# A change to a kernel

A Trainium2 kernel in raw Bass. Each change is traced through the code before it is run; then its result is given, and at the end why.

## The inputs

From the reference program:

~~~python
D_MODEL = 1024
BATCH = 1
SEQ = 512
DEPTH = 2
SWA_Q_HEADS = 8
SWA_KV_HEADS = 2
SWA_HEAD_DIM = 64
WINDOW = 128
ROT_DIM = SWA_HEAD_DIM // 4
ROPE_THETA = 500000.0
GDN_HEADS = 4
GDN_HEAD_DIM = 128
CONV_K = 4
GDN_CHUNK = 64
RET_HEADS = 4
RET_QK_DIM = 256
RET_V_DIM = 512
RET_CHUNK = 128
XPOS_THETA = 10000.0
N_GROUPS = 4
EXPERTS_PER_GROUP = 8
N_EXPERTS = N_GROUPS * EXPERTS_PER_GROUP
TOP_K = 2
D_EXPERT = 512
MOE_BLOCK = 128
EPS = 1e-6
SWA_Q_W = SWA_Q_HEADS * SWA_HEAD_DIM
SWA_KV_W = SWA_KV_HEADS * SWA_HEAD_DIM
GDN_W = GDN_HEADS * GDN_HEAD_DIM
EVEN_SPLITS = (SWA_Q_W, SWA_KV_W, SWA_KV_W, 3 * GDN_W, GDN_W, GDN_HEADS, GDN_HEADS)
EVEN_IN = SWA_Q_W + 2 * SWA_KV_W + 4 * GDN_W + 2 * GDN_HEADS
EVEN_MIX = SWA_Q_W + GDN_W
RET_QK_W = RET_HEADS * RET_QK_DIM
RET_V_W = RET_HEADS * RET_V_DIM
ODD_SPLITS = (RET_QK_W, RET_QK_W, RET_V_W, RET_V_W)
ODD_IN = 2 * RET_QK_W + 2 * RET_V_W
ODD_MIX = RET_V_W
kernel_name = 'hybrid_swa_gdn_retention_hmoe'
def setup_inputs(seed: int = 0) -> dict:
    key = jax.random.key(seed)
    ks = jax.random.split(key, 24)
    f32 = jnp.float32
    n_even = (DEPTH + 1) // 2
    n_odd = DEPTH // 2
    def normal(k, shape, scale):
        return jax.random.normal(k, shape, f32) * scale
    def gain(k, shape):
        return 1.0 + 0.02 * jax.random.normal(k, shape, f32)
    dt = jnp.exp(jax.random.uniform(ks[5], (n_even, GDN_HEADS), f32, np.log(1e-3), np.log(1e-1)))
    return {
        'x': normal(ks[0], (BATCH, SEQ, D_MODEL), 1.0),
        'ln_mix_even': gain(ks[1], (n_even, D_MODEL)),
        'w_in_even': normal(ks[2], (n_even, D_MODEL, EVEN_IN), D_MODEL ** -0.5),
        'conv_w_even': normal(ks[3], (n_even, CONV_K, 3 * GDN_W), CONV_K ** -0.5),
        'a_log_even': jnp.log(jax.random.uniform(ks[4], (n_even, GDN_HEADS), f32, 1.0, 16.0)),
        'dt_bias_even': dt + jnp.log(-jnp.expm1(-dt)),
        'q_gain_even': gain(ks[6], (n_even, SWA_HEAD_DIM)),
        'k_gain_even': gain(ks[7], (n_even, SWA_HEAD_DIM)),
        'sinks_even': normal(ks[8], (n_even, SWA_Q_HEADS), 1.0),
        'gdn_gain_even': gain(ks[9], (n_even, GDN_HEAD_DIM)),
        'w_out_even': normal(ks[10], (n_even, EVEN_MIX, D_MODEL), EVEN_MIX ** -0.5),
        'ln_mix_odd': gain(ks[11], (n_odd, D_MODEL)),
        'w_in_odd': normal(ks[12], (n_odd, D_MODEL, ODD_IN), D_MODEL ** -0.5),
        'w_out_odd': normal(ks[13], (n_odd, ODD_MIX, D_MODEL), ODD_MIX ** -0.5),
        'ln_ffn': gain(ks[14], (DEPTH, D_MODEL)),
        'w_router_group': normal(ks[15], (DEPTH, D_MODEL, N_GROUPS), D_MODEL ** -0.5),
        'b_router_group': normal(ks[16], (DEPTH, N_GROUPS), 0.01),
        'w_router_expert': normal(ks[17], (DEPTH, D_MODEL, N_EXPERTS), D_MODEL ** -0.5),
        'b_router_expert': normal(ks[18], (DEPTH, N_EXPERTS), 0.01),
        'w_gate': normal(ks[19], (DEPTH, N_EXPERTS, D_MODEL, D_EXPERT), D_MODEL ** -0.5),
        'w_up': normal(ks[20], (DEPTH, N_EXPERTS, D_MODEL, D_EXPERT), D_MODEL ** -0.5),
        'w_down': normal(ks[21], (DEPTH, N_EXPERTS, D_EXPERT, D_MODEL), D_EXPERT ** -0.5),
    }
def setup_inputs(seed=0):
    import zlib
    import numpy as np
    out = dict(_drawn_inputs(seed))
    spreads = {}
    factors = {'k_gain_even': 2.751}
    for name, (base, spread) in spreads.items():
        noise = np.random.default_rng([zlib.crc32(name.encode()), seed]).standard_normal(out[name].shape)
        drawn = base * np.exp(spread * noise) if base else spread * noise
        out[name] = jnp.asarray(drawn.astype(out[name].dtype))
    for name, factor in factors.items():
        out[name] = (out[name] * factor).astype(out[name].dtype)
    return out
~~~

## The kernel

This version passes the check below. Parts that the changes do not touch are left out, as marked.

~~~python
from contextlib import ExitStack
import numpy as np
import concourse.bass as bass
from concourse import mybir
F32 = mybir.dt.float32
F32R = mybir.dt.float32r
I32 = mybir.dt.int32
ALU = mybir.AluOpType
ACT = mybir.ActivationFunctionType
AX = mybir.AxisListType.X
P = 128
D = 1024
SEQ = 512
NT = SEQ // P
KT = D // P
EPS = 1e-6
BIG = 1e30
RING = 6
SLOT = 4096
# ... lines 20 to 24 left out
RH, RQ, RV = 4, 256, 512
NG, EPG, NE, DE = 4, 8, 32, 512
SLOTS = 64
NR = NG + NE
def constants():
    i = np.arange(P)
    same = (i[:, None] // CH) == (i[None, :] // CH)
    even = {
        "ident": np.eye(P),
        "ones": np.ones((P, P)),
        "before": i[:, None] < i[None, :],
        "cum": same & (i[:, None] <= i[None, :]),
        "chunk": same,
        "later": np.where(i[:, None] > i[None, :], BIG, 0.0),
    }
    r, c = i[:, None] % HB, np.arange(HB)[None, :]
    even["diag"] = r == c
    for lv in range(LEVELS - 1):
        b = 1 << lv
        even[f"level{lv}"] = (r // (2 * b) == c // (2 * b)) & ((r // b) % 2 == 1) & ((c // b) % 2 == 0)
    q, k = i[:, None], np.arange(2 * P)[None, :] - P
    even["window"] = np.where((q - k >= 0) & (q - k < P), 0.0, -BIG)
    half = ADH // 8
    inv = (np.float32(1.0) / np.float32(500000.0) ** (np.arange(half, dtype=np.float32) * np.float32(2.0) / np.float32(16))).astype(np.float32)
# ... lines 49 to 55 stand in the diff
    ang = (np.arange(SEQ, dtype=np.float32)[None, :] * freq[:, None]).astype(np.float32).astype(np.float64)
    odd["xcos"], odd["xsin"] = np.cos(ang), np.sin(ang)
    lg = np.log(1.0 - 2.0 ** (-5.0 - np.arange(RH)))
    kscale = RQ ** -0.5
    for h in range(RH):
        rel = np.arange(SEQ)[None, :] - i[:, None]
        odd[f"decay{h}"] = np.where(rel >= 0, np.exp(np.maximum(rel, 0) * lg[h]), 0.0) * kscale
    return even, odd
def columns(tables):
    at, n = {}, 0
    for name, a in tables.items():
        at[name] = (n, n + a.shape[1])
        n += a.shape[1]
    return at, n
def program(nc, x, ln_mix_even, w_in_even, conv_w_even, a_log_even, dt_bias_even, q_gain_even, k_gain_even,
# ... lines 71 to 78 left out
    with ctx:
        def sb(name, shape, dt=F32):
            return ctx.enter_context(nc.sbuf_tensor(name, shape, dt))
        def sem(name):
            return ctx.enter_context(nc.semaphore(name))
        def sb_twin(name, shape):
            at = -(-nc.sbuf_base // 32) * 32
# ... lines 86 to 88 left out
        X = sb("X", [P, NT, D])
# ... lines 90 to 94 left out
        rstd = sb("rstd", [P, NT])
        mhalf = sb("mhalf", [P, 64])
        WR = sb("WR", [P, KT, NR])
        br = sb("br", [P, NR])
# ... lines 99 to 102 left out
        AU, AU_r = sb_twin("AU", [P, 10 * P])
        PARAMS = 16 * 7
        PB = [ctx.enter_context(nc.psum_tensor(f"bank{i}", [P, 512], F32)) for i in range(8)]
        def const(name):
            a, b = ce[name]
            return CE[:, a:b]
        ident, ones = const("ident"), const("ones")
# ... lines 110 to 175 left out
        w_landed = [sem(f"w_landed{s}") for s in range(RING)]
        ident_in, consts_in, params_in, odd_in, router_in, gcol_in = (sem(s) for s in (
            "ident_in", "consts_in", "params_in", "odd_in", "router_in", "gcol_in"))
        gain_in = [sem(f"gain_in{i}") for i in range(2)]
        mhalf_set = sem("mhalf_set")
        turns = sem("turns")
        resid = sem("resid")
        ss_done, rstd_done, xn_done, tr_done, tr_out_a, tr_out_d = (sem(s) for s in (
            "ss_done", "rstd_done", "xn_done", "tr_done", "tr_out_a", "tr_out_d"))
        act_step, dve_step, pool_step = sem("act_step"), sem("dve_step"), sem("pool_step")
        S = {}
        def sg(name):
            if name not in S:
                S[name] = sem(name)
            return S[name]
        class Steps:
            def __init__(self, eng, s):
                self.eng, self.sem, self.n = eng, s, 0
# ... lines 194 to 201 stand in the diff
        def alone(eng):
            eng.sem_inc(turns, 1)
        R_EVEN, R_MOE0, R_ODD, R_MOE1 = 8, 12, 12 + 32, 12 + 32 + 4
        TR_OUT = (0, 16, 20, 36, 40)
        NORM_BANKS = {0: ((0, 1, 2, 3), (4, 5, 6, 7)), 2: ((6, 7, 4, 5), (6, 7, 4, 5))}
        def x_wait(eng, ph, t):
            if ph == 0:
                eng.wait_ge(sg(f"x_in{t}"), 16)
            else:
                eng.wait_ge(resid, [0, 2 * (t + 1), R_EVEN + t + 1, R_ODD - 8 + 2 * (t + 1)][ph])
# ... lines 212 to 221 left out
        def norm_act_out(act, ph, q):
            if q == 0:
                act.wait_ge(gain_in[ph // 2], 16)
                if ph:
                    act.wait_ge(*moe_wait(0, "y", NE))
            for k in range(KT):
                at, bank, gain = norm_at(ph, q, k)
                act.wait_ge(tr_done, 8 * ph + 4 * q + k // 2 + 1)
                act.activation((HTU if ph else HTU0)[at], bank, ACT.Copy, scale=gain).then_inc(tr_out_a, 1)
        def norm_pool(pool, ph, step, tiles=range(NT)):
            for t in tiles:
                if ph and t == 0:
                    pool.wait_ge(*((xn_done, NT), moe_wait(0, "routed", 1), (sg("r_zs"), NT * RH))[ph - 1])
                pool.wait_ge(ss_done, NT * ph + t + 1)
                step.then(pool.tensor_scalar(rstd[:, t:t + 1], sumsq[:, t:t + 1], 1.0 / D, EPS, ALU.mult, ALU.add))
                pool.tensor_tensor(rstd[:, t:t + 1], rstd[:, t:t + 1], mhalf[:, 0:1], ALU.pow).then_inc(rstd_done, 1)
        def gain_load(eng, i):
            eng.dma_start(gmix[:, i, :], gains[i][0].rearrange("(p k) -> p k", p=P)).then_inc(gain_in[i], 16)
        def norm_dve(dve, t):
            dve.wait_ge(rstd_done, t + 1)
            dve.tensor_scalar(XN[:, t, :], X[:, t, :], rstd[:, t:t + 1], None, ALU.mult).then_inc(xn_done, 1)
        def norm_dve_out(dve, ph, q, ks):
            for k in ks:
                at, bank, gain = norm_at(ph, q, k)
# ... lines 246 to 248 left out
                dve.scalar_tensor_tensor(HT_r[at], bank, gain, (HTU if ph else HTU0)[at].bitcast(F32), ALU.mult, ALU.subtract).then_inc(tr_out_d, 1)
# ... lines 250 to 264 left out
        s_ = Carve(SCR, SCR_N)
# ... lines 266 to 299 left out
        def split_kvq_act(act, i):
            c, up, a = kvq_part(i)
            act.wait_ge(w_landed[c], landed(c))
            act.copy(up[:, a], slot_of(c)[:, a]).then_inc(sg("e_upper"), 1)
        def split_kvq_dve(dve, i):
            c, up, a = kvq_part(i)
            dve.wait_ge(sg("e_upper"), i + 1)
            dve.tensor_tensor(ring_r[:, c, a], slot_of(c)[:, a], up[:, a].bitcast(F32), ALU.subtract).then_inc(sg("kvq_lower"), 1)
        def gdn_part(a, n):
            return a.rearrange("p (k s n) -> p k s n", k=KT, s=4)[:, :, n % 4, :]
        def split_gdn_act(act, n):
# ... lines 311 to 319 left out
            act.copy(gdn_part(WU0, n), gdn_part(slot_of(c), n)).then_inc(sg("e_upper"), 1)
        def split_gdn_lower(eng, n):
# ... lines 322 to 324 left out
            eng.wait_ge(sg("e_upper"), E_GDN + n + 1)
            eng.tensor_tensor(gdn_part(ring_r[:, c % RING, :], n), gdn_part(slot_of(c), n), gdn_part(WU0, n).bitcast(F32), ALU.subtract).then_inc(sg("e_lower"), 1)
        def oute_part(i):
            return c_oute + i // 4, slice(i % 4 * SLOT // 4, (i % 4 + 1) * SLOT // 4)
        def split_oute_act(act, i):
# ... lines 330 to 332 left out
            act.copy(ring_r[:, 4 + i // 4, a], slot_of(c)[:, a]).then_inc(sg("e_upper"), 1)
        def attn_pe(pe):
# ... lines 335 to 352 left out
            pe.matmul(PB[1][:, 0:16], const("chunk"), g_val, start=True, stop=True).then_inc(sg("g_cum"), 1)
# ... lines 354 to 404 left out
        def attn_act(act, step):
            for n in range(8):
                t = n % 4
                act.wait_ge(sg("a_proj"), n + 1)
                if n < 4:
                    act.copy(A1[:, t, 512:776], PB[n][:, 0:264]).then_inc(sg("a_proj_out"), 1)
# ... lines 411 to 427 left out
            for t in range(NT):
                act.wait_ge(sg("a_qt"), t + 1)
                act.copy(qT[:, :, t * P:(t + 1) * P], PB[2 + t % 2][:, :].rearrange("p (j q) -> p j q", j=4)).then_inc(sg("a_qt_out"), 1)
            act.copy(kT, PB[6][:, :]).then_inc(sg("a_qt_out"), 1)
# ... lines 432 to 434 left out
            for t in range(NT):
# ... lines 436 to 448 left out
                for hp in range(4):
                    act.wait_ge(sg("a_pt"), 4 * t + hp + 1)
                    o = PT[:, 2 * hp:2 * hp + 2, w]
                    act.copy(o, PB[4 + hp % 2][:, :].rearrange("p (h n) -> p h n", h=2)[:, :, w]).then_inc(sg("a_pt_out"), 1)
# ... lines 453 to 599 left out
        s_.n = mixed
        areas = dict(scr=s_, ht=Carve(HT[:, :, :].rearrange("p k n -> p (k n)"), KT * SEQ),
                     ring=Carve(ring[:, 2:4, :].rearrange("p a n -> p (a n)"), 2 * SLOT))
        def b512(first="scr"):
# ... lines 604 to 644 left out
        def sq(bank, r, t, n=0):
# ... lines 646 to 986 left out
        def products_dve(dve, h, step):
            H = heads[h]
            table = lambda name: const(name)[:, None, :].to_broadcast([P, NT, HB])
            step.wait()
# ... lines 991 to 995 left out
            step.wait()
            dve.tensor_tensor(H.Cc, H.Ec, table("level0"), ALU.mult).then_inc(sg("d_T"), 1)
            dve.wait_ge(sg("d_T"), nth(h, 0, LEVELS))
            dve.tensor_tensor(H.Tc, table("diag"), H.Cc, ALU.subtract).then_inc(sg("d_Tm"), 1)
# ... lines 1000 to 1009 left out
        def gdn_dve(dve, step):
            bc = lambda name, n=P: const(name)[:, None, :].to_broadcast([P, NT, n])
            sq4 = lambda bank, n=0: t4(bank[:, n * NT * HB:(n + 1) * NT * HB])
            def split_oute(i):
                c, a = oute_part(i)
                dve.wait_ge(sg("e_upper"), E_OUT + i + 1)
                dve.tensor_tensor(ring_r[:, c % RING, a], slot_of(c)[:, a], ring_r[:, 4 + i // 4, a].bitcast(F32), ALU.subtract).then_inc(sg("e_lower"), 1)
# ... lines 1017 to 1019 left out
            def later(h):
                H = heads[h]
                dve.wait_ge(*pair_stage("diff", h))
# ... lines 1023 to 1028 left out
            def rest(h):
# ... lines 1030 to 1042 left out
            def level_out(h, lv):
# ... lines 1044 to 1047 left out
                step.wait()
# ... lines 1049 to 1051 left out
                elif lv == LEVELS - 2:
                    step.then(dve.tensor_tensor(H.TTm[lo, :, lo], H.TTc[lo], b[lo], ALU.subtract))
                    dve.tensor_tensor(H.TTm[hi, :, hi], H.TTc[hi], b[hi], ALU.subtract).then_inc(sg("d_T"), 1)
                else:
                    dve.tensor_tensor(H.TTc, H.TTc if lv else bc("diag", HB), b, ALU.subtract).then_inc(sg("d_T"), 1)
                if 0 < lv < LEVELS - 1:
                    dve.wait_ge(sg("d_Tm"), nth(h, lv - 1, LEVELS - 1))
                    dve.tensor_tensor(H.Tc, H.Tc, sq4(H.B, 1), ALU.subtract).then_inc(sg("d_Tm"), 1)
            def step_out(h, n):
                H = heads[h]
                if n < NT - 1:
                    dve.wait_ge(sg("d_S"), nth(h, n, NT))
                    dve.wait_ge(sg("d_kv_new"), nth(h, n, NT - 1))
                    dve.scalar_tensor_tensor(H.St, H.St, H.eGB[:, n, P - 1:P], H.A[:, GD:2 * GD], ALU.mult, ALU.add).then_inc(sg("d_S"), 1)
            def gated(h):
# ... lines 1067 to 1070 left out
                step.wait()
# ... lines 1072 to 1127 left out
        def raw(l, t):
            a = raw_at[l] + t % 2 * 1024
            return SCR[:, a:a + 1024].rearrange("p (k n) -> p k n", k=KT)
# ... lines 1131 to 1153 left out
        def oute_dve(dve):
# ... lines 1155 to 1157 left out
            for n in range(8):
# ... lines 1159 to 1161 left out
                dve.tensor_tensor(xs, xs, out_bank(n)[:, :], ALU.add).then_inc(resid, 1)
# ... lines 1163 to 1165 left out
        def r32(a):
            return SCR_r[:, s_.n - a.shape[1]:s_.n]
        PAIRS = NE // 2
        s_.n, s_.size = 0, CO_AT
        tg = lambda a: a.rearrange("p (t n) -> p t n", t=NT)
        OH, OHG = tg(r32(s_(NT * P))), tg(s_(NT * P))
        XG, XTt = s_(D), s_(D).rearrange("p (k n) -> p k n", k=KT)
        SIL, HHT = s_(512), s_(512)
        YU, YL = r32(s_(D)), r32(s_(D))
        OTG = [s_(512) for _ in range(2)]
# ... lines 1176 to 1193 stand in the diff
        def route_of(name):
            return next((by for by, stages in ROUTE.items() if name in stages), None)
        def moe_sem(l, name):
            return sg(route_of(name) or (f"m_{name}" if name in PER_LAYER else f"m{l}_{name}"))
        OVER = dict(pe=("v_gat", "v_xt", "v_g0", "v_g1", "v_u0", "v_u1", "v_ht", "v_y0", "v_y1", "v_comb"),
                    act=("v_xg", "v_sil", "v_ht_out", "v_y_upper"),
                    dve=("v_ones", "v_oh", "v_xt_out", "v_hh", "v_y_lower", "v_added"))
        def over_done(l, name):
            return next(sg(f"m{l}_over_{eng}") for eng, stages in OVER.items() if name in stages)
        def over_wait(l, name, n):
            stages = next(x for x in OVER.values() if name in x)
            return over_done(l, name), n * len(stages) + stages.index(name) + 1
        def moe_wait(l, name, value):
# ... lines 1207 to 1217 stand in the diff
                pool.wait_ge(*moe_wait(0, "routed", 1))
            pool.dma_start(WR[:, :, 0:NG], k_rows(w_router_group[l], 0, NG)).then_inc(router_in, 16)
            pool.dma_start(WR[:, :, NG:NR], k_rows(w_router_expert[l], 0, NE)).then_inc(router_in, 16)
            pool.dma_start(br[:, 0:NG], b_router_group[l:l + 1, :].to_broadcast([P, NG])).then_inc(router_in, 16)
            pool.dma_start(br[:, NG:NR], b_router_expert[l:l + 1, :].to_broadcast([P, NE])).then_inc(router_in, 16)
        R_BANK = PB[6]
        def raw_bank(t, kk):
            return PB[2 * (t % 2) + kk]
        def raw_pe(pe, l, t):
            ph = 2 * l + 1
            x_wait(pe, ph, t)
            if t == 0:
                pe.wait_ge(*((sg("r_o_out"), NT * RH) if l else (resid, 2)))
            if t >= 2:
                pe.wait_ge(tr_out_a, TR_OUT[ph] + t - 1)
                pe.wait_ge(tr_out_d, TR_OUT[ph] + t - 1)
            for kk in range(2):
# ... lines 1235 to 1241 stand in the diff
                if l:
# ... lines 1243 to 1251 stand in the diff
            if n == 5:
                logits_pe(pe, l, 0)
            if n == 6:
                raw_pe(pe, l, 1)
            if n == 7:
# ... lines 1257 to 1264 stand in the diff
            eng.wait_ge(tr_done, 8 * ph + 2 * t + kk + 1)
            if t >= 2:
                eng.wait_ge(*moe_wait(l, f"logits{t - 2}", 1))
            return copy(raw(l, t)[:, 4 * kk:4 * kk + 4, :], raw_bank(t, kk)[:, :].rearrange("p (k q) -> p k q", k=4))
# ... lines 1269 to 1272 left out
        def router_act(act, l):
            ph = 2 * l + 1
            act.wait_ge(*((sg("r_tr"), NT * RH) if l else (sg("m_tr"), 8)))
            def upper(t):
                act.wait_ge(rstd_done, NT * ph + t + 1)
                act.activation(by_parity(XNU[:, t, :]), by_pairs(X[:, t, :]), ACT.Copy, scale=rstd[:, t:t + 1]).then_inc(moe_sem(l, "xn_upper"), 1)
            for t in range(NT):
# ... lines 1280 to 1282 left out
                raw_out(act, act.copy, l, t, 0).then_inc(tr_out_a, 1)
                if t >= 2:
                    upper(t)
        def router_gain(dve, l):
            dve.wait_ge(router_in, 64 * (l + 1))
            dve.wait_ge(gcol_in, 16)
            dve.tensor_tensor(WR[:, :, :], WR[:, :, :], gcol[:, l, :, None].to_broadcast([P, KT, NR]), ALU.mult).then_inc(moe_sem(l, "gain"), 1)
        def lower_dve(dve, l, t):
            dve.wait_ge(*moe_wait(l, "xn_upper", t + 1))
            dve.scalar_tensor_tensor(by_parity(XN_r[:, t, :]), by_pairs(X[:, t, :]), rstd[:, t:t + 1], by_parity(XNU[:, t, :].bitcast(F32)),
                                     ALU.mult, ALU.subtract).then_inc(moe_sem(l, "xn_lower"), 1)
# ... lines 1294 to 1301 left out
        def keep_clock(pe, n):
            for _ in range(n):
                pe.matmul(PB[7][:, :], ones, CE[:, 0:512], start=True, stop=True)
        def route_pe(pe, l):
# ... lines 1306 to 1320 stand in the diff
            act.activation(e2, m2, ACT.Exp).then_inc(ms("rexp"), 1)
        def route_dve(dve, l, step):
# ... lines 1323 to 1370 stand in the diff
        LAST_ORDER = (0, 2, 1, 4, 3, 6, 5, 7)
        def comb_bank(m):
            return BC[m % 2]
        def last_bank(n):
            return PB[(6, 7, 4, 5, 0, 1, 2, 3)[n]]
        BG, BU = BX
        def freed(l, q, n):
# ... lines 1378 to 1388 stand in the diff
            for j in range(4):
                mm = pe.transpose(BX[g][:, j * P:(j + 1) * P], XG[:, g * 512 + j:(g + 1) * 512:4], ident)
            return mm
        def xt_copy(dve, l, g):
            return dve.tensor_tensor(XTt[:, g:KT:2, :], BX[g][:, :].rearrange("p (k n) -> p k n", k=4),
                                     gcol[:, l, g:KT:2, None].to_broadcast([P, 4, P]), ALU.mult)
# ... lines 1395 to 1402 left out
        def x_tile(k, u):
            return XTt[:, k, u * SLOTS:(u + 1) * SLOTS]
# ... lines 1405 to 1447 left out
        def is_at(i, n):
            return isinstance(i, int) and i == n
        def experts_pe(pe, l):
            ms = lambda n: moe_sem(l, n)
            mw = lambda n, v: moe_wait(l, n, v)
            last = PAIRS - 1
            def gate(i):
# ... lines 1455 to 1457 left out
                hidden_mm(pe, BG, range(2), w_two(l, 0, KT)).then_inc(ms("gate"), 1)
# ... lines 1459 to 1467 left out
            def down(i):
                for u in range(2):
                    pe.wait_ge(*w_need(l, 4 + u, i))
                if not is_at(i, 0):
# ... lines 1472 to 1475 left out
            def combine(i, b, ms_):
                for m in ms_:
                    if m == 0:
                        pe.wait_ge(*mw("y_lower", 2 * i + 2))
                        pe.wait_ge(*mw("ot_out", i + 1))
                    if not (is_at(i, 0) and m < 2):
                        pe.wait_ge(*mw("added", 8 * i + m - 1))
# ... lines 1483 to 1494 stand in the diff
            def slots_transposed(i):
                if not is_at(i, 0):
                    pe.wait_ge(*mw("gs_out", i))
                pe.wait_ge(*mw("ohg", i + 1))
                ot_mm(pe).then_inc(ms("ot"), 1)
            def pair(i, b):
                gate(i)
                up(i)
                more = not is_at(i, last)
                before = not is_at(i, 0)
                if before:
# ... lines 1506 to 1509 left out
                if before:
# ... lines 1511 to 1536 left out
            pe.wait_ge(*mw("routed", 1))
            n_most = pe.value_load(cnt[0:1, 0:1], min_val=0, max_val=SEQ)
            with pe.If(n_most > SLOTS):
                with pe.Fori(1, SEQ // SLOTS) as b:
                    with pe.Fori(0, PAIRS) as i:
                        n = (b - 1) * PAIRS + i
                        def wait(name):
                            pe.wait_ge(*over_wait(l, name, n))
                            alone(pe)
# ... lines 1546 to 1548 left out
                        wait("v_oh")
# ... lines 1550 to 1552 left out
                        wait("v_xg")
# ... lines 1554 to 1556 left out
                        wait("v_xt_out")
# ... lines 1558 to 1560 left out
                        wait("v_hh")
                        ht_mm(pe).then_inc(over_done(l, "v_ht"), 1)
                        wait("v_ht_out")
# ... lines 1564 to 1568 left out
                        wait("v_y_lower")
# ... lines 1570 to 1572 left out
                        wait("v_added")
        def experts_act(act, l, step):
            ms = lambda n: moe_sem(l, n)
            mw = lambda n, v: moe_wait(l, n, v)
            last = PAIRS - 1
            def x_gathered(i, half):
                act.wait_ge(*mw("gat", 2 * i + half + 1))
                act.copy(XG[:, half * 512:(half + 1) * 512], BX[half][:, :]).then_inc(ms("xg"), 1)
# ... lines 1581 to 1593 left out
            def pair(i, b):
                more = not is_at(i, last)
                act.wait_ge(*mw("gate", i + 1))
# ... lines 1597 to 1600 left out
                act.copy(HHT, BH[:, :]).then_inc(ms("ht_out"), 1)
# ... lines 1602 to 1609 left out
            act.wait_ge(*mw("routed", 1))
            n_most = act.value_load(cnt[0:1, 0:1], min_val=0, max_val=SEQ)
            with act.If(n_most > SLOTS):
                with act.Fori(1, SEQ // SLOTS) as b:
                    with act.Fori(0, PAIRS) as i:
# ... lines 1615 to 1622 left out
                        act.copy(HHT, BH[:, :]).then_inc(over_done(l, "v_ht_out"), 1)
# ... lines 1624 to 1626 left out
        def experts_dve(dve, l, step):
            ms = lambda n: moe_sem(l, n)
            mw = lambda n, v: moe_wait(l, n, v)
            last = PAIRS - 1
            pair_slots = const("slot")[:, None, None, :].to_broadcast([P, NT, 2, SLOTS])
            by_pair = lambda a: a.rearrange("p t (u s) -> p t u s", u=2)
            def of_pair(a, i):
                cols = a[:, :, slice(2 * i, 2 * i + 2) if isinstance(i, int) else bass.ds(2 * i, 2)]
# ... lines 1635 to 1640 stand in the diff
                dve.wait_ge(*mw("xt", 2 * i + g + 1))
                xt_copy(dve, l, g).then_inc(ms("xt_out"), 1)
            def hidden(i, b):
                dve.wait_ge(*mw("sil", i + 1))
                dve.wait_ge(*mw("gs_out", i + 1))
                dve.wait_ge(*mw("up", i + 1))
                hidden_mul(dve, b).then_inc(ms("hh"), 1)
            def y_out(i):
                for half in range(2):
                    if l == 0 and is_at(i, last) and upto > 2 and half == 0:
# ... lines 1651 to 1653 left out
            def add(i, m):
                dve.wait_ge(*mw("comb", 8 * i + m + 1))
                if not is_at(i, 0):
                    dve.wait_ge(*mw("added", 8 * i + m - 7))
                dve.tensor_tensor(x_part(m), x_part(m), comb_bank(m)[:, :], ALU.add).then_inc(ms("added"), 1)
            def add_last(n, m):
                dve.wait_ge(*mw("comb", 8 * last + n + 1))
                dve.wait_ge(*mw("added", 8 * last + m - 7))
                dve.tensor_tensor(x_part(m), x_part(m), last_bank(n)[:, :], ALU.add).then_inc(ms("added"), 1)
# ... lines 1663 to 1666 left out
            def pair(i, b):
                more = not is_at(i, last)
                if more:
                    dve.wait_ge(*mw("gat", 2 * i + 2))
                    dve.wait_ge(*mw("ohg", i + 1))
                    one_hots(i + 1).then_inc(ms("oh"), 1)
                dve.wait_ge(*mw("gs_out", i + 1))
                ot_ones(dve, b).then_inc(ms("ot_out"), 1)
                if more:
                    dve.wait_ge(*mw("oh", i + 2))
                    dve.wait_ge(*mw("ot", i + 1))
                    gated(i + 1).then_inc(ms("ohg"), 1)
                hidden(i, b)
                adds(i - 1, range(6))
                if more:
                    x_out(i + 1, 0)
                adds(i - 1, (6, 7))
# ... lines 1684 to 1690 stand in the diff
            gated(0).then_inc(ms("ohg"), 1)
            x_out(0, 0)
            x_out(0, 1)
            pairs_loop(dve, pair)
            base = (R_EVEN, R_ODD)[l]
            n_most = dve.value_load(cnt[0:1, 0:1], min_val=0, max_val=SEQ)
            with dve.If(n_most < SLOTS + 1):
# ... lines 1698 to 1702 left out
            with dve.If(n_most > SLOTS):
# ... lines 1704 to 1706 left out
                with dve.Fori(1, SEQ // SLOTS) as b:
                    dve.tensor_scalar(POSM, POSM, -float(SLOTS), None, ALU.add).then_inc(ms("v_pos"), 1)
                    dve.wait_ge(ms("v_pos"), b)
                    alone(dve)
                    with dve.Fori(0, PAIRS) as i:
                        n = (b - 1) * PAIRS + i
                        one_hots(i).then_inc(over_done(l, "v_ones"), 1)
# ... lines 1714 to 1732 left out
        def experts_sp(sp, l):
            mats = (w_gate[l], w_up[l], w_down[l])
            def load(i, q):
                c = c_moe[l] + q
                sp.wait_ge(*(released[c - RING] if is_at(i, 0) else freed(l, q, i)))
# ... lines 1738 to 1744 left out
        def overflow_sp(sp, l):
            ms = lambda n: moe_sem(l, n)
            mw = lambda n, v: moe_wait(l, n, v)
            sp.wait_ge(*mw("routed", 1))
            n_most = sp.value_load(cnt[0:1, 0:1], min_val=0, max_val=SEQ)
            with sp.If(n_most > SLOTS):
                sp.wait_ge(*mw("y", NE))
# ... lines 1752 to 1762 left out
        s_.n = 0
        two = lambda a: a.rearrange("p (m n) -> p m n", m=2)
        QR, KR = (two(s_(1024)) for _ in range(2))
# ... lines 1766 to 1783 left out
        def split_act(act, j, qs=range(4)):
            c = odd_at[odd_order[j]][1]
            act.wait_ge(w_landed[c % RING], landed(c))
            if j < 2:
                act.wait_ge(*moe_wait(0, ("up", "y")[j], (PAIRS, NE)[j]))
            else:
                act.wait_ge(*left[j - 2])
            for q in qs:
                at = slice(q * SLOT // 4, (q + 1) * SLOT // 4)
                act.copy(WU[j % 2][:, at], slot_of(c)[:, at]).then_inc(sg("r_upper"), 1)
        def split_lower(eng, j, qs=range(4)):
            c = odd_at[odd_order[j]][1]
            for q in qs:
                at = slice(q * SLOT // 4, (q + 1) * SLOT // 4)
                eng.wait_ge(sg("r_upper"), 4 * j + q + 1)
                eng.tensor_tensor(ring_r[:, c % RING, at], slot_of(c)[:, at], WU[j % 2][:, at].bitcast(F32), ALU.subtract).then_inc(sg("r_lower"), 1)
# ... lines 1800 to 1931 left out
        def ret_act(act, step):
            act.wait_ge(odd_in, 16)
            at = lambda name, h: odd_at[name, h][0]
            act.wait_ge(rstd_done, NT * 3)
            def z_out(h, t):
                act.wait_ge(sg("r_z"), NT * h + t + 1)
                act.activation(ZS[:, t, :], PB[4 + t % 2][:, :], ACT.Silu, scale=rstd[:, t:t + 1]).then_inc(sg("r_zs"), 1)
            def yt_out(h, t):
                act.wait_ge(sg("r_tr"), NT * h + t + 1)
                act.copy(YTr[:, t], PB[6 + t % 2][:, :].rearrange("p (j q) -> p j q", j=4)).then_inc(sg("r_yt"), 1)
            for h in range(RH):
                split_act(act, at("z", h))
                for t in range(NT):
                    act.wait_ge(sg("r_v"), NT * h + t + 1)
                    act.activation(VO[:, t, :], PB[4 + t % 2][:, :], ACT.Copy, scale=rstd[:, t:t + 1]).then_inc(sg("r_v_out"), 1)
                for kt in range(NT):
                    act.wait_ge(sg("r_at"), NT * h + kt + 1)
                    act.copy(AUs[kt], ATr[kt]).then_inc(sg("r_ah"), 1)
# ... lines 1950 to 1965 left out
        def ret_pool(pool, step):
            at = lambda name, h: odd_at[name, h][0]
# ... lines 1968 to 1976 left out
        def ret_dve(dve, step):
# ... lines 1978 to 1995 left out
            both = ((0, QR), (1, KR))
# ... lines 1997 to 2067 left out
        def _(sp):
# ... lines 2069 to 2111 left out
        def _(pool):
# ... lines 2113 to 2147 left out
        def _(act):
# ... lines 2149 to 2171 left out
        def _(dve):
# ... lines 2173 to 2195 left out
        def _(pe):
# ... lines 2197 to 2210 left out
    return np.ascontiguousarray(np.concatenate([np.asarray(a, np.float32) for a in tables.values()], axis=1))
# ... lines 2212 to 2225 left out
~~~

## The check

Each version is built for the chip and then run in the instruction-level simulator with its race detector on. The run must end, and the outputs must be finite and agree with the reference within bounds. A version can fail by a data race, a semaphore race, a deadlock, NaN or inf, wrong values, a read of memory that it has not written, or a refusal by the build. The simulator fills memory that was never written with NaN and refuses most reads of bytes that still belong to an earlier tile.

## Change 1, to the kernel above

~~~diff
--- before.py
+++ after.py
@@ -49,7 +49,7 @@
     ang = (np.arange(SEQ, dtype=np.float32)[:, None] * inv[None, :]).astype(np.float32)
     ang = ang.reshape(NT, P, half).transpose(1, 0, 2).reshape(P, NT * half).astype(np.float64)
     even["rcos"], even["rsin"] = np.cos(ang), np.sin(ang)
-    even["slot"] = np.broadcast_to(np.arange(SLOTS), (P, SLOTS))
+    even["slot"] = np.broadcast_to(1 + np.arange(SLOTS), (P, SLOTS))
     even["first"] = np.broadcast_to(16 - np.arange(EPG), (P, EPG))
     odd = {}
     freq = (np.float32(1.0) / np.float32(10000.0) ** np.linspace(0.0, 1.0, RQ // 2, dtype=np.float32)).astype(np.float32)
@@ -194,8 +194,9 @@
             def __call__(self, ins):
                 ins.then_inc(self.sem, 1)
                 self.n += 1
-            def wait(self):
-                self.eng.wait_ge(self.sem, self.n)
+                return self.n
+            def wait(self, n=None):
+                self.eng.wait_ge(self.sem, self.n if n is None else n)
             def then(self, ins):
                 self(ins)
                 self.wait()
@@ -1176,18 +1177,17 @@
         OT = [SCR_r[:, s_.n - 1024 + 512 * b:s_.n - 512 + 512 * b] for b in range(2)]
         GSL = s_(2)
         XNU = HT_r[:, :, :].rearrange("p k n -> p (k n)").rearrange("p (t n) -> p t n", t=NT)
-        LG = tg(s_(NT * NR))
-        dg, eg, selg, ohg = (tg(s_(16)) for _ in range(4))
-        EL4 = s_(NT * 32).rearrange("p (t e g) -> p t e g", t=NT, g=NG)
-        EL, EL2, dd, oh1, oh2 = (tg(s_(NT * EPG)) for _ in range(5))
-        gmax, vmax, m1, m2, e2, gate1, gate2, rsg = (s_(NT) for _ in range(8))
-        M1, M2, POSM, GG = (tg(s_(NT * NE)) for _ in range(4))
-        MMz = s_((NT + 1) * NE)
+        LG = tg(AU[:, 0:NT * NR])
+        before_r, ones_r = (AU_r[:, NT * NR + n * P:NT * NR + (n + 1) * P] for n in range(2))
+        dg, eg, ohg, m1g, m2g, v1g, v2g, gap, go1, go2 = (tg(s_(16)) for _ in range(10))
+        gmax, vmax, m2, e2, gate1, gate2, rsg = (s_(NT) for _ in range(7))
+        M1, M2, MG, POSM, GG = (tg(s_(NT * NE)) for _ in range(5))
+        MMz = r32(s_((NT + 1) * NE))
         MM = tg(MMz[:, 0:NT * NE])
         cnt_f = s_(1)
         cnt = sb("cnt", [P, 1], I32)
-        ROUTE = dict(m_route_pe=("logits0", "logits1", "logits2", "logits3", "counts"), m_route_dve=("gain", "gdiff", "ediff", "masks", "routed"))
-        PER_LAYER = dict(rexp=2, xn_upper=NT, xn_lower=NT,
+        ROUTE = dict(m_route_pe=("logits0", "logits1", "logits2", "logits3", "counts"), m_route_dve=("gain", "gdiff", "ediff", "masks", "oh_first", "routed"))
+        PER_LAYER = dict(rexp=3, xn_upper=NT, xn_lower=NT,
                          **dict.fromkeys(("oh", "ohg", "ot", "ot_out", "gs_out", "gate", "up", "sil", "hh", "ht", "ht_out"), PAIRS),
                          **dict.fromkeys(("gat", "xg", "xt", "xt_out", "y", "y_upper", "y_lower"), NE),
                          **dict.fromkeys(("comb", "added"), 8 * PAIRS))
@@ -1207,11 +1207,6 @@
             if by := route_of(name):
                 return sg(by), l * len(ROUTE[by]) + ROUTE[by].index(name) + value
             return moe_sem(l, name), value + l * PER_LAYER.get(name, 0)
-        def one_hot(dve, step, out_oh, diff):
-            n = out_oh.shape[2]
-            step.then(dve.scalar_tensor_tensor(out_oh, diff, 0.0, const("first")[:, None, 0:n].to_broadcast([P, NT, n]), ALU.is_equal, ALU.mult))
-            step.then(dve.tensor_reduce(vmax, out_oh, AX, ALU.max))
-            step.then(dve.tensor_tensor(out_oh, out_oh, vmax[:, :, None].to_broadcast([P, NT, n]), ALU.is_equal))
         def route_pool(pool, l):
             if l:
                 pool.wait_ge(*moe_wait(0, "logits3", 1))
@@ -1220,7 +1215,8 @@
             pool.dma_start(WR[:, :, NG:NR], k_rows(w_router_expert[l], 0, NE)).then_inc(router_in, 16)
             pool.dma_start(br[:, 0:NG], b_router_group[l:l + 1, :].to_broadcast([P, NG])).then_inc(router_in, 16)
             pool.dma_start(br[:, NG:NR], b_router_expert[l:l + 1, :].to_broadcast([P, NE])).then_inc(router_in, 16)
-        R_BANK = PB[6]
+        def logit_bank(t):
+            return (PB[6] if t < NT - 1 else PB[4])[:, t * NR:(t + 1) * NR]
         def raw_bank(t, kk):
             return PB[2 * (t % 2) + kk]
         def raw_pe(pe, l, t):
@@ -1235,7 +1231,7 @@
                 for j in range(4):
                     mm = pe.transpose(raw_bank(t, kk)[:, j * P:(j + 1) * P], X[:, t, 4 * kk + j:D:KT], ident)
                 mm.then_inc(tr_done, 1)
-        def logits_pe(pe, l, t):
+        def logits_pe(pe, l, t, ks=range(KT)):
             ph = 2 * l + 1
             if t == 0:
                 pe.wait_ge(*moe_wait(l, "gain", 1))
@@ -1243,9 +1239,10 @@
                     pe.wait_ge(sg("r_ytl"), NT * RH)
             pe.wait_ge(tr_out_a, TR_OUT[ph] + t + 1)
             pe.wait_ge(tr_out_d, TR_OUT[ph] + t + 1)
-            for k in range(KT):
-                mm = pe.matmul(R_BANK[:, t * NR:(t + 1) * NR], raw(l, t)[:, k, :], WR[:, k, :], start=(k == 0), stop=(k == KT - 1))
-            mm.then_inc(moe_sem(l, f"logits{t}"), 1)
+            for k in ks:
+                mm = pe.matmul(logit_bank(t), raw(l, t)[:, k, :], WR[:, k, :], start=(k == 0), stop=(k == KT - 1))
+            if KT - 1 in ks:
+                mm.then_inc(moe_sem(l, f"logits{t}"), 1)
         def router_pe(pe, l, n):
             if n == 4:
                 raw_pe(pe, l, 0)
@@ -1257,8 +1254,10 @@
                 raw_pe(pe, l, 2)
                 logits_pe(pe, l, 1)
             if n == 8:
-                logits_pe(pe, l, 2)
+                logits_pe(pe, l, 2, range(4))
                 raw_pe(pe, l, 3)
+                logits_pe(pe, l, 2, range(4, KT))
+                keep_clock(pe, 1)
                 logits_pe(pe, l, 3)
         def raw_out(eng, copy, l, t, kk):
             ph = 2 * l + 1
@@ -1306,15 +1305,19 @@
             ms = lambda n: moe_sem(l, n)
             mw = lambda n, v: moe_wait(l, n, v)
             keep_clock(pe, 4)
+            pe.wait_ge(*mw("rexp", 1))
             pe.wait_ge(*mw("masks", 1))
-            pe.matmul(PB[5][:, 0:(NT + 1) * NE], const("before"), MMz, start=True, stop=False)
+            pe.matmul(PB[5][:, 0:(NT + 1) * NE], before_r, MMz, start=True, stop=False)
             for u in range(NT):
-                mm = pe.matmul(PB[5][:, (u + 1) * NE:(NT + 1) * NE], ones, MM[:, u:u + 1, :].to_broadcast([P, NT - u, NE]), start=False, stop=(u == NT - 1))
+                mm = pe.matmul(PB[5][:, (u + 1) * NE:(NT + 1) * NE], ones_r, MM[:, u:u + 1, :].to_broadcast([P, NT - u, NE]), start=False, stop=(u == NT - 1))
             mm.then_inc(ms("counts"), 1)
             keep_clock(pe, 1)
         def route_act(act, l):
             ms = lambda n: moe_sem(l, n)
             mw = lambda n, v: moe_wait(l, n, v)
+            act.wait_ge(*mw("logits0", 1))
+            act.copy(before_r, const("before"))
+            act.copy(ones_r, ones).then_inc(ms("rexp"), 1)
             act.wait_ge(*mw("gdiff", 1))
             act.activation(eg, dg, ACT.Exp).then_inc(ms("rexp"), 1)
             act.wait_ge(*mw("ediff", 1))
@@ -1323,48 +1326,74 @@
             ms = lambda n: moe_sem(l, n)
             mw = lambda n, v: moe_wait(l, n, v)
             bt = lambda a, n: a[:, :, None].to_broadcast([P, NT, n])
-            dve.wait_ge(*mw("logits3", 1))
-            dve.wait_ge(rstd_done, NT * (2 * l + 2))
-            step.then(dve.tensor_tensor(LG, tg(R_BANK[:, 0:NT * NR]), bt(rstd[:, :], NR), ALU.mult))
-            step.then(dve.tensor_tensor(LG, LG, br[:, None, :].to_broadcast([P, NT, NR]), ALU.add))
-            step.then(dve.tensor_reduce(gmax, LG[:, :, 0:NG], AX, ALU.max))
-            dve.tensor_tensor(dg, LG[:, :, 0:NG], bt(gmax, NG), ALU.subtract).then_inc(ms("gdiff"), 1)
+            by_group = lambda a: a.rearrange("p t (g e) -> p t g e", g=NG)
+            per_group = lambda a: a[:, :, :, None].to_broadcast([P, NT, NG, EPG])
+            rows = lambda a: a.rearrange("p t (g e) -> p (t g) e", g=NG)
+            first_of = const("first")[:, None, :].to_broadcast([P, NT * NG, EPG])
+            lg, le = LG[:, :, 0:NG], by_group(LG[:, :, NG:NR])
+            oh1, oh2, both, gaps, rest = (by_group(a) for a in (M1, M2, MG, POSM, GG))
+            for t in range(NT):
+                dve.wait_ge(*mw(f"logits{max(t, 2)}", 1))
+                dve.wait_ge(rstd_done, NT * (2 * l + 1) + t + 1)
+                step(dve.scalar_tensor_tensor(LG[:, t, :], logit_bank(t), rstd[:, t:t + 1], br[:, :], ALU.mult, ALU.add))
+            step.wait()
+            group = step(dve.tensor_reduce(gmax, lg, AX, ALU.max))
+            expert = step(dve.tensor_reduce(m1g, le, AX, ALU.max))
+            step.wait(group)
+            dve.tensor_tensor(dg, lg, bt(gmax, NG), ALU.subtract).then_inc(ms("gdiff"), 1)
+            step.wait(expert)
+            expert = step(dve.tensor_tensor(gaps, le, per_group(m1g), ALU.subtract))
             dve.wait_ge(*mw("gdiff", 1))
-            one_hot(dve, step, ohg, dg)
-            step.then(dve.tensor_tensor(EL4, LG[:, :, NG:NR].rearrange("p t (g e) -> p t e g", g=NG),
-                                        ohg[:, :, None, :].to_broadcast([P, NT, EPG, NG]), ALU.mult))
-            step.then(dve.tensor_reduce(EL, EL4, AX, ALU.add))
-            step.then(dve.tensor_reduce(m1, EL, AX, ALU.max))
-            step.then(dve.tensor_tensor(dd, EL, bt(m1, EPG), ALU.subtract))
-            one_hot(dve, step, oh1, dd)
-            step.then(dve.scalar_tensor_tensor(EL2, oh1, -BIG, EL, ALU.mult, ALU.add))
-            step.then(dve.tensor_reduce(m2, EL2, AX, ALU.max))
-            step.then(dve.tensor_tensor(dd, EL2, bt(m2, EPG), ALU.subtract))
-            one_hot(dve, step, oh2, dd)
-            dve.tensor_tensor(m2, m2, m1, ALU.subtract).then_inc(ms("ediff"), 1)
-            for M, oh in ((M1, oh1), (M2, oh2)):
-                step(dve.tensor_tensor(M.rearrange("p t (g e) -> p t g e", g=NG), ohg[:, :, :, None].to_broadcast([P, NT, NG, EPG]),
-                                       oh[:, :, None, :].to_broadcast([P, NT, NG, EPG]), ALU.mult))
-            step(dve.memset(MMz[:, NT * NE:(NT + 1) * NE], 0.0))
-            step.wait()
-            dve.tensor_tensor(MM, M1, M2, ALU.add).then_inc(ms("masks"), 1)
+            group = step(dve.scalar_tensor_tensor(ohg, dg, 0.0, const("first")[:, None, 0:NG].to_broadcast([P, NT, NG]), ALU.is_equal, ALU.mult))
+            step.wait(expert)
+            expert = step(dve.scalar_tensor_tensor(rows(M1), rows(POSM), 0.0, first_of, ALU.is_equal, ALU.mult))
+            step.wait(group)
+            group = step(dve.tensor_reduce(vmax, ohg, AX, ALU.max))
+            step.wait(expert)
+            expert = step(dve.tensor_reduce(v1g, oh1, AX, ALU.max))
+            step.wait(group)
+            group = step(dve.tensor_tensor(ohg, ohg, bt(vmax, NG), ALU.is_equal))
+            step.wait(expert)
+            expert = step(dve.tensor_tensor(oh1, oh1, per_group(v1g), ALU.is_equal))
+            step(dve.tensor_scalar(MMz[:, NT * NE:(NT + 1) * NE], ones[:, 0:NE], 0.0, None, ALU.mult))
+            step.wait(expert)
+            step.then(dve.scalar_tensor_tensor(GG, M1, -BIG, LG[:, :, NG:NR], ALU.mult, ALU.add))
+            step.then(dve.tensor_reduce(m2g, rest, AX, ALU.max))
+            expert = step(dve.tensor_tensor(gaps, rest, per_group(m2g), ALU.subtract))
+            gate = step(dve.tensor_tensor(gap, m2g, m1g, ALU.subtract))
+            step.wait(expert)
+            expert = step(dve.scalar_tensor_tensor(rows(M2), rows(POSM), 0.0, first_of, ALU.is_equal, ALU.mult))
+            step.wait(gate)
+            gate = step(dve.tensor_tensor(gap, gap, ohg, ALU.mult))
+            step.wait(expert)
+            expert = step(dve.tensor_reduce(v2g, oh2, AX, ALU.max))
+            step.wait(gate)
+            dve.tensor_reduce(m2, gap, AX, ALU.add).then_inc(ms("ediff"), 1)
+            step.wait(expert)
+            step.then(dve.tensor_tensor(oh2, oh2, per_group(v2g), ALU.is_equal))
+            step.then(dve.tensor_tensor(MG, M1, M2, ALU.add))
+            dve.tensor_tensor(by_group(MM), both, per_group(ohg), ALU.mult).then_inc(ms("masks"), 1)
+            dve.wait_ge(*mw("rexp", 3))
+            step.then(dve.tensor_reduce(rsg, eg, AX, ALU.add))
+            step.then(dve.scalar_tensor_tensor(gate1, e2, 1.0, rsg, ALU.add, ALU.mult))
+            step.then(dve.reciprocal(gate1, gate1))
             dve.wait_ge(*mw("counts", 1))
             dve.wait_ge(*mw("masks", 1))
-            step.then(dve.scalar_tensor_tensor(POSM, tg(PB[5][:, 0:NT * NE]), 1.0, MM, ALU.add, ALU.mult))
-            step.then(dve.tensor_scalar(POSM, POSM, -1.0, None, ALU.add))
+            step.then(dve.scalar_tensor_tensor(POSM, tg(PB[5][:, 0:NT * NE]), 1.0, MM.bitcast(F32), ALU.add, ALU.mult))
         def gates_dve(dve, l, step):
             ms = lambda n: moe_sem(l, n)
             mw = lambda n, v: moe_wait(l, n, v)
-            bt = lambda a: a[:, :, None].to_broadcast([P, NT, NE])
-            dve.wait_ge(*mw("rexp", 2))
-            step.then(dve.tensor_reduce(rsg, eg, AX, ALU.add))
-            step.then(dve.scalar_tensor_tensor(gate1, e2, 1.0, rsg, ALU.add, ALU.mult))
-            step.then(dve.reciprocal(gate1, gate1))
+            bt = lambda a: a[:, :, None].to_broadcast([P, NT, NG])
+            by_group = lambda a: a.rearrange("p t (g e) -> p t g e", g=NG)
+            per_group = lambda a: a[:, :, :, None].to_broadcast([P, NT, NG, EPG])
+            step(dve.tensor_reduce(cnt_f, PB[5][:, NT * NE:(NT + 1) * NE], AX, ALU.max))
+            step(dve.tensor_tensor(go1, ohg, bt(gate1), ALU.mult))
+            step.wait()
             step.then(dve.tensor_tensor(gate2, gate1, e2, ALU.mult))
-            step(dve.tensor_tensor(M1, M1, bt(gate1), ALU.mult))
-            step.then(dve.tensor_tensor(M2, M2, bt(gate2), ALU.mult))
+            step(dve.tensor_tensor(by_group(M1), by_group(M1), per_group(go1), ALU.mult))
+            step.then(dve.tensor_tensor(go2, ohg, bt(gate2), ALU.mult))
+            step.then(dve.tensor_tensor(by_group(M2), by_group(M2), per_group(go2), ALU.mult))
             step(dve.tensor_tensor(GG, M1, M2, ALU.add))
-            step.then(dve.tensor_reduce(cnt_f, PB[5][:, NT * NE:(NT + 1) * NE], AX, ALU.max))
             dve.tensor_copy(cnt[:, :], cnt_f).then_inc(ms("routed"), 1)
             dve.wait_ge(*mw("routed", 1))
         BX, BH, BOT, BY, BC = PB[0:2], PB[2], PB[3], PB[4:6], PB[6:8]
@@ -1378,11 +1407,12 @@
             return moe_wait(l, ("gate", "up", "y")[q // 2], n if q < 4 else 2 * n)
         def one(e):
             return slice(e, e + 1) if isinstance(e, int) else bass.ds(e, 1)
-        def gather_mm(pe, half, lower_ready=None):
+        def gather_mm(pe, half, ready=()):
             for i, part in enumerate((XNU, XN_r)):
                 for t in range(NT):
-                    if i and not t and lower_ready:
-                        pe.wait_ge(*lower_ready)
+                    for at, sem_value in ready:
+                        if at == (i, t):
+                            pe.wait_ge(*sem_value)
                     mm = pe.matmul(BX[half][:, :], OH[:, t, :], part[:, t, half * 512:(half + 1) * 512], start=(t + i == 0), stop=(t == NT - 1 and i == 1))
             return mm
         def xt_mm(pe, g):
@@ -1483,12 +1513,15 @@
                     comb_mm(pe, comb_bank(m), m, b).then_inc(ms("comb"), 1)
             def gather(i, half):
                 if half == 0:
-                    pe.wait_ge(*mw("oh", i + 1))
                     if is_at(i, 0):
+                        pe.wait_ge(*mw("oh_first", 1))
                         pe.wait_ge(*mw("xn_upper", NT))
+                    else:
+                        pe.wait_ge(*mw("oh", i + 1))
                 if not is_at(i, 0):
                     pe.wait_ge(*mw(("sil", "hh")[half], i))
-                gather_mm(pe, half, mw("xn_lower", NT) if is_at(i, 0) and half == 0 else None).then_inc(ms("gat"), 1)
+                ready = (((0, 2), mw("oh", 1)), ((1, 0), mw("xn_lower", NT - 1)), ((1, NT - 1), mw("xn_lower", NT)))
+                gather_mm(pe, half, ready if is_at(i, 0) and half == 0 else ()).then_inc(ms("gat"), 1)
             def x_transposed(i, g):
                 pe.wait_ge(*mw("xg", 2 * i + g + 1))
                 xt_mm(pe, g).then_inc(ms("xt"), 1)
@@ -1635,6 +1668,10 @@
                 return cols[:, :, :, None].to_broadcast([P, NT, 2, SLOTS])
             def one_hots(i):
                 return dve.tensor_tensor(by_pair(OH), pair_slots, of_pair(POSM, i), ALU.is_equal)
+            def one_hots_first(ts):
+                n = ts.stop - ts.start
+                return dve.tensor_tensor(OH[:, ts, :].rearrange("p t (u s) -> p t u s", u=2), const("slot")[:, None, None, :].to_broadcast([P, n, 2, SLOTS]),
+                                         POSM[:, ts, 0:2, None].to_broadcast([P, n, 2, SLOTS]), ALU.is_equal)
             def gated(i):
                 return dve.tensor_tensor(by_pair(OHG), by_pair(OH).bitcast(F32), of_pair(GG, i), ALU.mult)
             def x_out(i, g):
@@ -1684,7 +1721,8 @@
                 if more:
                     x_out(i + 1, 1)
                 y_out(i)
-            one_hots(0).then_inc(ms("oh"), 1)
+            one_hots_first(slice(0, 2)).then_inc(ms("oh_first"), 1)
+            one_hots_first(slice(2, NT)).then_inc(ms("oh"), 1)
             lower_dve(dve, l, NT - 1)
             gates_dve(dve, l, step)
             dve.wait_ge(*mw("oh", 1))
~~~

### Trace

1. The hunks, in order.
- Table `slot` becomes 1..64.
- `Steps.__call__` returns its count; `wait(n)` takes a value.
- `LG` moves to `AU[:, 0:144]`; `before_r`, `ones_r` are new `AU_r` views; `MMz` becomes `r32`; `oh_first` joins `m_route_dve`; `rexp` goes to 3.
- `one_hot` is removed.
- `logit_bank(t)`: `PB[6]` for t<3, `PB[4]` for t=3.
- `logits_pe` takes `ks`; `router_pe` splits tile 2 around `raw_pe(pe, l, 3)`.
- `route_pe` waits `rexp` 1; `route_act` adds two copies.
- `route_dve` and `gates_dve` are rewritten.
- `gather_mm` and `gather` take staged waits.
- `one_hots(0)` splits into two `one_hots_first`.

2. Slots. The old `POSM` was (count+1)·MM−1, matched against 0..63. The new one is (count+1)·MM, matched against 1..64. An unrouted 0 matches no slot. In overflow, 65−64=1 matches slot 1 and an unrouted −64 matches none. The two shifts cancel.

3. Semaphore counts. `m_route_dve` has six stages: gain 1, gdiff 2, ediff 3, masks 4, oh_first 5, routed 6, and 7 to 12 for layer 1. The printed vector order is `gdiff`, `ediff`, `masks`, `oh_first`, then `routed` inside `gates_dve`, which matches the tuple. `rexp` gets the `ones_r` copy (1), `eg` (2) and `e2` (3), and `PER_LAYER` is 3. The vector engine waits 3 before reading `eg` and `e2`. `oh` still receives one increment for pair 0, from the second half. Can `oh_first` be confused with `masks` or `routed`? `step.then` on `POSM` follows `dve.wait_ge(*mw("masks", 1))`. `routed` follows several `step.then` waits that name only `dve_step`; the Trainium skill, "PSUM — Partial Sum Buffer", gives the vector queue as strict FIFO, and one engine alone increments this semaphore.

4. The new copies. `act.copy(before_r, const("before"))` carries no increment; only `act.copy(ones_r, ones)` does. Does `rexp` 1 cover the first copy? The increment fires on completion of the second instruction on the same strict FIFO queue, and the kernel prints the same form for the tensor engine (`mm.then_inc` on the last matmul). The two copies write columns 144:272 and 272:400 of `AU`, disjoint, within 1280. `route_pe` waits `rexp` 1 before its first read. Coverage of the first copy rests on that queue order alone, so it remains a risk.

5. Earlier users of `AU`. `act.copy(AUs[kt], ATr[kt])` in retention presumably lands in `AU`; the definition of `AUs` and its readers are left out. For l=1 the copies wait `logits0`, and `logits_pe` at t=0 waits `r_ytl` at 16, the end of the last head. For l=0, the layer 1 writes come after `odd_in` and the retention chain, later than `counts`. In layer 1 the overwrite of `before_r` follows layer 0's `counts` matmuls, since `logits0` is a later matmul and matmuls complete in program order per "TensorE: Matmul & The Clock Gate". `LG` writes wait `logits2`, later still.

6. PSUM banks. For t=0,1,2 the vector engine waits `logits2` and reads `PB[6]` columns 0:36, 36:72, 72:108. What does the tensor engine write meanwhile? `keep_clock` writes `PB[7]`, `logits3` writes `PB[4][:, 108:144]`, and `raw_pe(pe, l, 3)` writes `PB[2]` and `PB[3]` before tile 2's second half. None is bank 6. The t=3 read waits `logits3`. The split group has `start` at k=0 and continues at k=4 without it; the transposes between go to other banks, so bank 6's written-bits stand. `logits2` increments only when 7 is in `ks`, once.

7. Is `PB[4]` free at `logits3`? `out_bank(n)` is left out. `raw_pe(pe, l, 3)` calls `x_wait` for `resid` at 2·(3+1)=8 (l=0) or `R_ODD`−8+8=44 (l=1), the last residual add, which reads the output banks. That wait precedes `logits3` in the tensor queue. The next writer of `PB[4]` is `BY`, long after `masks`. `keep_clock(pe, 1)` on `PB[7]` also stands after that wait.

8. The `raw` buffer. `raw_out` for t=3 overwrites half 1 after `logits1`; tile 2 reads half 0. `raw_pe` t=3 waits `tr_out` at base+2, already implied by base+3 in `logits_pe` t=2. No cycle arises: the second half of tile 2 needs only tile 2's copies.

9. `route_dve` chain, same-engine hazards.
- `dg` follows `wait(group)`; `gaps` (`POSM`) follows `wait(expert)`.
- `ohg` follows `gdiff`; `M1` follows the `gaps` wait.
- `vmax`, `v1g` and both `is_equal` lines each wait their producer; later waits on larger counts cover the last `ohg` write.
- `GG` = M1·(−BIG)+logits follows `wait(expert)`.
- The second `gaps` write overwrites `POSM`, whose reader was waited earlier.
- `gap` waits `gate` twice; `m2` is read only by the scalar engine after `ediff`.
- The `MMz` tail write has no wait of its own count immediately, but `step.then(GG)` waits a higher count.
- `MM` follows `step.then(MG)`.
The final `POSM` write follows `counts` and `masks`.

10. Values. Top-1 and top-2 are taken in every group, then masked by `ohg`. `gap`·`ohg` summed gives m2−m1 of the chosen group; m2g is finite because each group keeps seven unmasked experts, so no inf·0 occurs. `M1`·`go1`+`M2`·`go2` equals the old `GG`. `MM`, `before` and `ones` hold 0 or 1, which float32r keeps exactly. The tail is `ones`·0.0, written before the matmul reads it.

11. Operands. `scalar_tensor_tensor` on `LG[:, t, :]` has one PSUM input, an SBUF pointer scalar and `br`, all from partition 0. `rows(M1)` merges t and g with steps 32 and 8, contiguous, shape [128,16,8], matching `first_of`. `rstd_done` at 4·(2l+1)+t+1 gives 5..8 and 13..16. Both operands of the `counts` matmuls are float32r, written under their `_r` names: `before_r`, `ones_r`, `MM`. `r32(s_(160))` takes the range just carved. Is a zero-step float32r moving operand of 128, 96, 64, 32 columns legal? The Trainium skill does not say. `br` is covered by `router_gain`'s `router_in` wait, earlier on the same engine.

12. `gates_dve`. `cnt_f` and `go1` are waited by `step.wait()`; `gate2` by `then`; the `M1` update is covered by the `go2` wait; `GG` has `step` only, and `routed` fires on the following instruction and is waited. `gate1` comes from `route_dve`, waited there. `PB[5]` is read after `counts`.

13. Gather for pair 0. Tiles 0,1 of `OH` wait `oh_first`; tile 2 waits `oh` 1; (1,0) waits `xn_lower` 3; (1,3) waits `xn_lower` 4, produced by `lower_dve(dve, l, NT - 1)` after the one-hots and independent of the gather. The other three `lower_dve` calls are left out. Half 1 follows all these waits.

14. Space. The carve loses `LG` 144, `EL4` 128, five of 32 and one of 4, and gains six of 16 and `MG` 128: a net fall of 212 words.

15. Weighing. No printed line gives a certain fault. A build objection to the float32r operands would come first, then a race report on the `before_r` copy or on `AU`. The riskiest new access is the `PB[4]` write at `logits3`, closed by `x_wait` in `raw_pe(pe, l, 3)`. The version is expected to pass.

Verdict before the run: it passes the check (chance of passing: 66 in 100).

### Result

The version passed the check. It also gave the right result on a Trainium2 chip.

## Why change 1 passed

A near version failed with a data race:

~~~text
PsumBankConflict: PSUM bank conflict (core 0): DVE READ(bank6) and the earlier PE WRITE(bank6) both use PSUM bank 6, partitions 0-31, and nothing orders them: the earlier instruction is PE instruction #1819 and engine DVE is only synchronized with PE instructions through #1815.
Prior Instruction I-6653 :  PE Matmult out=[dt.float32@bank6_set+72:[[512, 128], [1, 36]]] in=[dt.float32@WR_set+252:[[288, 128], [1, 36]], dt.float32@SCR_set+10448:[[12600, 128], [1, 128]]] start_tensor_calc=False stop_tensor_calc=True tile_size=(128, 128) tile_position=(0, 0)  update:S[m_route_pe]++1
[cut]
~~~

From that version to this one:

~~~diff
--- before.py
+++ after.py
@@ -1216,5 +1216,6 @@
             pool.dma_start(br[:, 0:NG], b_router_group[l:l + 1, :].to_broadcast([P, NG])).then_inc(router_in, 16)
             pool.dma_start(br[:, NG:NR], b_router_expert[l:l + 1, :].to_broadcast([P, NE])).then_inc(router_in, 16)
-        R_BANK = PB[6]
+        def logit_bank(t):
+            return (PB[6] if t < NT - 1 else PB[4])[:, t * NR:(t + 1) * NR]
         def raw_bank(t, kk):
             return PB[2 * (t % 2) + kk]
@@ -1240,5 +1241,5 @@
             pe.wait_ge(tr_out_d, TR_OUT[ph] + t + 1)
             for k in ks:
-                mm = pe.matmul(R_BANK[:, t * NR:(t + 1) * NR], raw(l, t)[:, k, :], WR[:, k, :], start=(k == 0), stop=(k == KT - 1))
+                mm = pe.matmul(logit_bank(t), raw(l, t)[:, k, :], WR[:, k, :], start=(k == 0), stop=(k == KT - 1))
             if KT - 1 in ks:
                 mm.then_inc(moe_sem(l, f"logits{t}"), 1)
@@ -1333,7 +1334,7 @@
             oh1, oh2, both, gaps, rest = (by_group(a) for a in (M1, M2, MG, POSM, GG))
             for t in range(NT):
-                dve.wait_ge(*mw(f"logits{t}", 1))
+                dve.wait_ge(*mw(f"logits{max(t, 2)}", 1))
                 dve.wait_ge(rstd_done, NT * (2 * l + 1) + t + 1)
-                step(dve.scalar_tensor_tensor(LG[:, t, :], R_BANK[:, t * NR:(t + 1) * NR], rstd[:, t:t + 1], br[:, :], ALU.mult, ALU.add))
+                step(dve.scalar_tensor_tensor(LG[:, t, :], logit_bank(t), rstd[:, t:t + 1], br[:, :], ALU.mult, ALU.add))
             step.wait()
             group = step(dve.tensor_reduce(gmax, lg, AX, ALU.max))
~~~

The riskiest place is the per-tile read of the router logits while the tensor engine is still producing them. The rule is in the Trainium skill, "PSUM — Partial Sum Buffer": two engines on one bank and quadrant at once collide even at different columns, so the guard is by bank.

The near version kept all four tiles in `R_BANK = PB[6]` and waited `logits{t}` per tile. The message names the earlier write, I-6653: bank 6 at +72, 36 columns, `WR` at +252, incrementing `m_route_pe`. That is tile 2 (2·36=72) at k=7 (7·36=252). The vector read is not printed; it is likely tile 0's or tile 1's, whose wait does not cover tile 2.

Two lines close it. `dve.wait_ge(*mw(f"logits{max(t, 2)}", 1))` holds the reads of columns 0:108 until tile 2's last matmul is complete. `logit_bank` sends tile 3 to `PB[4]`, so `logits3` runs beside those reads in another bank, and its own read waits `logits3`. Either line alone is not run; by the rule, each would leave a conflict. The original kernel also used `PB[6]` for all tiles and was protected by one wait on `logits3` before its single read.

The near version on a chip is not run; the skill gives status 1004 and wrong reads for such an overlap.

The trace in hindsight. Step 6 decided it: reads of `PB[6]` wait `logits2`, and tile 3 goes to `PB[4]`. Step 15 ranked the `PB[4]` write as riskiest; the near version failed on the bank 6 reads instead.

Step 14 holds on a recount. One four-word name goes (`m1`: eight become seven); the loss is 144+128+160+4=436, the gain 96+128=224, and 212 holds. 

The simulator pass settles the doubts on the `before_r` copy and `AU` for the checker; the build accepted the zero-step float32r operand. Steps 5, 7 and 13 rested on left-out lines: `AUs`, `out_bank`, the other `lower_dve` calls.

To carry over. When one wait before a PSUM read is split into per-tile waits so that the reader starts early, list every matmul that can still be writing that bank during each read, whatever its columns. Each must be covered by the wait, be held until the read is done, or target another bank or quadrant.
